# A change to a kernel

A Trainium2 kernel in raw Bass. Each change is traced through the code before it is run; then its result is given, and at the end why.

## The inputs

From the reference program:

~~~python
D_MODEL = 1024
BATCH = 1
SEQ = 256
DEPTH = 2
DEC_BATCH = 1
DEC_SEQ = 32
PAST_LEN = 512
CHUNK = 64
MIX_WIDTH = D_MODEL
C_CONV = MIX_WIDTH // 2
CONV_WIDTH = 31
N_HEADS = 8
HEAD_DIM = (MIX_WIDTH - C_CONV) // N_HEADS
ATT_WIDTH = N_HEADS * HEAD_DIM
N_IDX_HEADS = 8
IDX_DIM = 64
MAX_TOPK = 256
Q_BLOCK = 128
D_FF = 2816
ROPE_THETA = 10000.0
EPS = 1e-6
ATT_SCALE = HEAD_DIM ** -0.5
IDX_SCALE = IDX_DIM ** -0.5
IDX_HEAD_SCALE = N_IDX_HEADS ** -0.5
IN_COLS = 2 * C_CONV + 3 * ATT_WIDTH + N_IDX_HEADS * IDX_DIM + IDX_DIM + N_IDX_HEADS
kernel_name = 'hymba_conformer_dsa_stream_step'
_drawn_inputs = setup_inputs
def setup_inputs(seed: int = 0) -> dict:
    key = jax.random.key(seed)
    ks = jax.random.split(key, 24)
    f32 = jnp.float32
    def nrm(k, shape, scale):
        return jax.random.normal(k, shape, f32) * scale
    def gain(k, shape):
        return 1.0 + 0.02 * jax.random.normal(k, shape, f32)
    return {
        'x_prompt': nrm(ks[0], (BATCH, SEQ, D_MODEL), 1.0),
        'x_sample': nrm(ks[1], (DEC_BATCH, DEC_SEQ, D_MODEL), 1.0),
        'cache_k': nrm(ks[2], (DEPTH, DEC_BATCH, PAST_LEN, N_HEADS, HEAD_DIM), 1.0),
        'cache_v': nrm(ks[3], (DEPTH, DEC_BATCH, PAST_LEN, N_HEADS, HEAD_DIM), 1.0),
        'cache_kidx': nrm(ks[4], (DEPTH, DEC_BATCH, PAST_LEN, IDX_DIM), 1.0),
        'state_conv': nrm(ks[5], (DEPTH, DEC_BATCH, CONV_WIDTH - 1, C_CONV), 0.5),
        'ffn1_norm_pre': gain(ks[6], (DEPTH, D_MODEL)),
        'ffn1_norm_post': gain(ks[7], (DEPTH, D_MODEL)),
        'ffn1_w_up': nrm(ks[8], (DEPTH, D_MODEL, 2 * D_FF), D_MODEL ** -0.5),
        'ffn1_w_down': nrm(ks[9], (DEPTH, D_FF, D_MODEL), D_FF ** -0.5),
        'mix_norm_pre': gain(ks[10], (DEPTH, D_MODEL)),
        'mix_norm_post': gain(ks[11], (DEPTH, D_MODEL)),
        'w_in': nrm(ks[12], (DEPTH, D_MODEL, IN_COLS), D_MODEL ** -0.5),
        'conv_w': nrm(ks[13], (DEPTH, CONV_WIDTH, C_CONV), CONV_WIDTH ** -0.5),
        'conv_b': nrm(ks[14], (DEPTH, C_CONV), 0.02),
        'conv_ln_g': gain(ks[15], (DEPTH, C_CONV)),
        'conv_ln_b': nrm(ks[16], (DEPTH, C_CONV), 0.02),
        'w_out': nrm(ks[17], (DEPTH, MIX_WIDTH, D_MODEL), MIX_WIDTH ** -0.5),
        'ffn2_norm_pre': gain(ks[18], (DEPTH, D_MODEL)),
        'ffn2_norm_post': gain(ks[19], (DEPTH, D_MODEL)),
        'ffn2_w_up': nrm(ks[20], (DEPTH, D_MODEL, 2 * D_FF), D_MODEL ** -0.5),
        'ffn2_w_down': nrm(ks[21], (DEPTH, D_FF, D_MODEL), D_FF ** -0.5),
    }
def setup_inputs(seed=0):
    import zlib
    import numpy as np
    out = dict(_drawn_inputs(seed))
    spreads = {}
    factors = {'ffn2_norm_pre': 3.009, 'ffn2_norm_post': 3.907}
    for name, (base, spread) in spreads.items():
        noise = np.random.default_rng([zlib.crc32(name.encode()), seed]).standard_normal(out[name].shape)
        drawn = base * np.exp(spread * noise) if base else spread * noise
        out[name] = __import__('jax').numpy.asarray(drawn.astype(out[name].dtype))
    for name, factor in factors.items():
        out[name] = (out[name] * factor).astype(out[name].dtype)
    return out
~~~

## The kernel

This version passes the check below. Parts that the changes do not touch are left out, as marked.

~~~python
from contextlib import ExitStack
import numpy as np
import concourse.bass as bass
from concourse import mybir
F32 = mybir.dt.float32
F32R = mybir.dt.float32r
ALU = mybir.AluOpType
ACT = mybir.ActivationFunctionType
P = 128
D = 1024
SEQ = 256
DEC = 32
T = SEQ + DEC
PAST = 512
SKEYS = PAST + DEC
DEPTH = 2
DFF = 2816
KD = D // P
KF = DFF // P
CC = 512
CT = CC // P
TAPS = 31
HIST = TAPS - 1
HEADS = 8
HD = 64
CHUNK = 64
THETA = 10000.0
TOPK_P = min(256, SEQ // 4)
TOPK_S = min(256, SKEYS // 4)
EPS = 1e-6
STRIP = 256
NEG = -1.0e30
BARRED = -1.0e38
# ... lines 34 to 41 stand in the diff
WARM_UP = (512,) * 10
FILL = (512,) * 3
QI_COL = 5 * CC
KI_COL = QI_COL + CC
WIDX = HD + HEADS
EXT = HIST + SEQ + HIST + DEC
CO = EXT - HIST
SAMPLE_AT = SEQ + HIST
U_UP, U_DOWN, U_IN, U_OUT = 4 * UP_STEPS, 24, 24, 8
U_LAYER = 2 * (U_UP + U_DOWN) + U_IN + U_OUT
QUAD = P // 4
TQ = (TAPS + 3) // 4
GROUPS = CC // QUAD
SPAN = CO + 4 * (TQ - 1)
SPAN0 = (0, P, T - P)
KEEP_BUSY = 3
# ... lines 58 to 61 left out
QI, A, G, Q, K, V = 0, 4, 8, 12, 16, 20
# ... lines 63 to 66 left out
def gain(n, l, c):
    return (n * DEPTH + l) * KD + c
def cvec(n, l, ct):
    return 6 * DEPTH * KD + (n * DEPTH + l) * CT + ct
def build(nc, ins, consts, outs):
    (y_prompt, y_sample, prompt_k, prompt_v, prompt_ki, prompt_conv,
     sample_k, sample_v, sample_ki, sample_conv) = outs
    with ExitStack() as ctx:
# ... lines 75 to 77 left out
        at = [0]
        def sb(name, shape, dt=F32):
            size = int(np.prod(shape[1:])) * 4
            t = nc.alloc_sbuf_tensor_at(name, list(shape), dt, offset=BASE + at[0])
            at[0] += (size + 31) // 32 * 32
            assert at[0] <= SIZE - 64, (name, at[0])
            return t
# ... lines 85 to 100 left out
        shared_a = at[0]
        upd = sb("upd", [P, 2 * T])
        tail_at = at[0]
        sil = sb("sil", [P, 2 * T])
        gt = sb("gt", [P, 2 * T])
        g_at = at[0]
        ghi = sb("ghi", [P, KF * T], F32R)
        glo = sb("glo", [P, KF * T], F32R)
        g_end = at[0]
        proj_at = at[0]
        proj = sb("proj", [P, 24 * T])
        ident = sb("ident", [P, P])
# ... lines 113 to 117 left out
        tap4 = sb("tap4", [P, DEPTH * GROUPS * TQ])
# ... lines 119 to 135 left out
        at[0] = g_at
        kTs = sb("kTs", [P, 4, SKEYS])
        rel_at = at[0]
        relS = sb("relS", [P, 2, SKEYS])
        maskS = sb("maskS", [P, SKEYS])
        ropa_at = at[0]
        ropa = sb("ropa", [P, 3, T])
        ropb = sb("ropb", [P, 3, T])
        kc_at = at[0]
        kc = sb("kc", [P, 4, CC])
        at[0] = kc_at
        rep = [sb("rep0", [P, 4, 2, SPAN])]
        kc_end = at[0]
# ... lines 149 to 151 left out
        assert at[0] <= g_end, at[0] - g_end
        at[0] = g_at
        sqx = sb("sqx", [P, KD, T])
        at[0] = rel_at
        prob = sb("prob", [P, 2, SKEYS])
        at[0] = ropa_at
        probP = sb("probP", [P, 4, 384])
        assert at[0] <= kc_at
        at[0] = g_at
        pairT = sb("pairT", [P, 4, 384])
        assert at[0] <= rel_at
        at[0] = proj_at
        krow = sb("krow", [P, 3, CC])
        crow = sb("crow", [HIST, 2, CC])
        assert at[0] <= proj_at + Q * T * 4
        at[0] = proj_at + QI * T * 4
        rep.append(sb("rep1", [P, 4, 2, SPAN]))
        assert at[0] <= proj_at + Q * T * 4
        at[0] = proj_at + Q * T * 4
        kidx = sb("kidx", [P, 4, 2 * HD])
        wtail = sb("wtail", [P, KD, WIDX])
        assert at[0] <= proj_at + K * T * 4
        at[0] = proj_at + K * T * 4
        kiTs = sb("kiTs", [P, SKEYS])
        taprow = sb("taprow", [P, DEPTH, P])
        prow = sb("prow", [120, P])
        assert at[0] <= proj_at + V * T * 4
# ... lines 179 to 184 stand in the diff
        assert at[0] <= g_at
        at[0] = g_at
        xrow = sb("xrow", [P, 3, D])
        fill = sb("fill", [P, 512], F32R)
        gain0 = sb("gain0", [KD, P])
        par0 = sb("par0", [P, KD])
        sqx0 = sb("sqx0", [P, KD, T])
        assert at[0] <= g_end
        ps = ctx.enter_context(nc.psum_tensor("ps", [P, 8 * 512], F32))
        def bank(b, rows=slice(0, P), lo=0, n=T):
            return ps[rows, 512 * b + lo:512 * b + lo + n]
        const_in = sem("const_in")
        ident_in = sem("ident_in")
        taps_in = sem("taps_in")
        taps_T = sem("taps_T")
# ... lines 200 to 212 left out
        x_ready = sem("x_ready")
# ... lines 214 to 229 left out
        y_saved = sem("y_saved")
        acc_ready = sem("acc_ready")
        rcol_ready = sem("rcol_ready")
# ... lines 233 to 299 left out
        xT_done = sem("xT_done")
        xrow_ready = sem("xrow_ready")
        yrow_ready = sem("yrow_ready")
        y_out = sem("y_out")
# ... lines 304 to 312 left out
        def _(sp):
            def load(q, wait, src, n=8):
                sp.wait_ge(lo_ready, wait)
                sp.dma_start(raw[:, q, 0:n, :], src).then_inc(loaded[q], 16)
            def up_step(f, i):
                w = w_of[f % 2][0]
                u = ffn_unit(f)
                load(0, u + 4 * i - 2, strip_view(w, f // 2, 0, D, i * STRIP))
                load(1, u + 4 * i, strip_view(w, f // 2, 0, D, i * STRIP + DFF))
            def down_step(f, i):
                w = w_of[f % 2][1]
                u = ffn_unit(f) + U_UP
                for r in range(6):
                    d, part = divmod(r, 3)
                    load(r % 2, u + 12 * i + 2 * r - 2,
                         strip_view(w, f // 2, part * 8 * P, PARTS[part] * P, (2 * i + d) * STRIP), PARTS[part])
            def in_step(m, i, c0):
                u = mix_unit(m)
                load(0, u + 4 * i - 2, strip_view("w_in", m, 0, D, c0))
                load(1, u + 4 * i, strip_view("w_in", m, 0, D, c0 + STRIP))
            def replicate(b):
                for j in range(4):
                    for g in range(4):
                        sp.dma_start(rep[b][QUAD * j:QUAD * (j + 1), g, :, :],
                                     ext[QUAD * g:QUAD * (g + 1), 2 * b:2 * b + 2, j:j + SPAN]).then_inc(rep_in[b], 16)
            def x_block(b):
                cols = slice(2 * b * P, 2 * (b + 1) * P)
                sp.dma_start(xrow[:, 0:2, cols],
                             ins["x_prompt"][0, :, cols].rearrange("(j p) d -> p j d", p=P)).then_inc(xcol_in[b], 16)
            def first_unit(rel, signal):
                q, half = divmod(rel, 2)
                w = ins["ffn1_w_up"][0].rearrange("(k p) n -> p k n", p=P)
                sp.dma_start(raw[:, q, :, half * P:(half + 1) * P],
                             w[:, :, bass.ds(q * DFF + half * P, P)]).then_inc(signal, 16)
            for f in range(2 * DEPTH):
                if f == 0:
                    x_block(0)
                    sp.dma_start(xrow[0:DEC, 2, :], ins["x_sample"][0]).then_inc(x_in, 16)
# ... lines 351 to 357 left out
                    for n, name in enumerate(("ffn1_norm_pre", "ffn1_norm_post", "mix_norm_pre", "mix_norm_post",
                                              "ffn2_norm_pre", "ffn2_norm_post")):
                        r = gain(n, 0, 0)
                        sp.dma_start(prow[r:r + DEPTH * KD, :],
                                     ins[name].rearrange("l (c p) -> (l c) p", p=P)).then_inc(par_in, 16)
                    for n, name in enumerate(("conv_b", "conv_ln_g", "conv_ln_b")):
                        r = cvec(n, 0, 0)
                        sp.dma_start(prow[r:r + DEPTH * CT, :],
# ... lines 366 to 368 left out
                if f % 2:
                    m = f // 2
                    up_step(f, 1)
                    sp.wait_ge(crow_ready, 2 * m + 2)
                    sp.wait_ge(krow_ready, 3 * m + 3)
                    sp.dma_start(prompt_conv[m, 0], crow[:, 0, :]).then_inc(late_out, 16)
                    sp.dma_start(sample_conv[m, 0], crow[:, 1, :]).then_inc(late_out, 16)
                    sp.dma_start(prompt_k[m, 0].rearrange("(j p) h d -> p j (h d)", p=P), krow[:, 0:2, :]).then_inc(late_out, 16)
                    sp.dma_start(sample_k[m, 0].rearrange("p h d -> p (h d)"), krow[0:DEC, 2, :]).then_inc(late_out, 16)
                with sp.Fori(2 if f % 2 else 1, UP_STEPS) as i:
                    up_step(f, i)
                if f % 2 == 0:
# ... lines 381 to 383 left out
                    sp.wait_ge(lo_ready, ffn_unit(f) + U_UP - 2)
                    sp.dma_start(wtail[:], w_tail).then_inc(tail_in, 16)
                    sp.dma_start(kidx[:, :, 0:HD], kix).then_inc(kidx_in, 16)
                    sp.dma_start(kidx[:, :, HD:2 * HD], kix).then_inc(kidx_in, 16)
                    sp.dma_start(statein[:], ins["state_conv"][m, 0]).then_inc(state_in, 16)
                with sp.Fori(0, 2) as i:
                    down_step(f, i)
                if f % 2 == 0:
                    in_step(m, 0, QI_COL)
                    in_step(m, 1, 0)
                    sp.wait_ge(x_ready, 8 * (3 * m + 1) + 1)
                    sp.dma_start(kc[:], ins["cache_k"][m, 0].rearrange("(j p) h d -> p j (h d)", p=P)).then_inc(kc_in, 16)
                    sp.dma_start(vc[:], ins["cache_v"][m, 0].rearrange("(j p) h d -> p j (h d)", p=P)).then_inc(vc_in, 16)
                    with sp.Fori(2, 5) as i:
                        in_step(m, i, (i - 1) * 2 * STRIP)
                    sp.wait_ge(u_ready, 4 * m + 4)
                    sp.wait_ge(st_ready, m + 1)
                    sp.wait_ge(kcT_done, 4 * m + 4)
                    replicate(0)
                    in_step(m, 5, 4 * 2 * STRIP)
                    replicate(1)
                    u = mix_unit(m) + U_IN
                    for i in range(2):
                        for q in range(2):
                            load(q, u + 4 * i + 2 * q - 2, strip_view("w_out", m, 0, D, (2 * i + q) * STRIP))
                    sp.wait_ge(vrow_ready, 3 * m + 3)
                    sp.wait_ge(kirow_ready, m + 1)
                    sp.dma_start(prompt_v[m, 0].rearrange("(j p) h d -> p j (h d)", p=P), vrow[:, 0:2, :]).then_inc(rows_out, 16)
                    sp.dma_start(sample_v[m, 0].rearrange("p h d -> p (h d)"), vrow[0:DEC, 2, :]).then_inc(rows_out, 16)
                    sp.dma_start(prompt_ki[m, 0].rearrange("(j p) d -> p j d", p=P), kirow[:, 0:2, :]).then_inc(rows_out, 16)
                    sp.dma_start(sample_ki[m, 0], kirow[0:DEC, 2, :]).then_inc(rows_out, 16)
            for half in range(2):
                cols = slice(half * 512, (half + 1) * 512)
# ... lines 417 to 423 stand in the diff
        @block.scalar
        def _(act):
            n_chain = [0]
            def link(ins_):
                n_chain[0] += 1
                ins_.then_inc(act_chain, 1)
                act.wait_ge(act_chain, n_chain[0])
            def split_hi(unit, raw_slot, split_slot, half, raw_count, n=8, old=True):
                act.wait_ge(loaded[raw_slot], 16 * raw_count)
                if old:
                    act.wait_ge(w_used, unit - 3)
                act.activation(whi[:, split_slot, 0:n, :], raw[:, raw_slot, 0:n, half * P:(half + 1) * P],
                               ACT.Copy).then_inc(hi_ready, 1)
            def split_quad(u0, i, rel, down_raw=None, old=True):
                q, half = divmod(rel, 2)
                split_hi(u0 + 4 * i + rel, q, rel, half, u0 // 4 + i + 1, 8, old)
            def split_x(s, hq, g, between=None):
                for c in range(KD):
                    if between is not None:
                        between(c)
                    act.wait_ge(x_ready, 8 * s + c + 1)
                    act.activation(hh[:, c, :], x[:, c, :], ACT.Copy, scale=par[:, g + c:g + c + 1]).then_inc(hh_ready, 1)
                    act.activation(sqx[:, c, :], x[:, c, :], ACT.Square).then_inc(sq_ready, 1)
            def pre_root(s):
                act.wait_ge(sx_done, s + 1)
                act.activation(root[:], bank(6), ACT.Sqrt, bias=epsc[:, 0:1], scale=1.0 / D).then_inc(root_ready, 1)
            def post_root(s, half_step):
                k = 4.0 if half_step else 1.0
                act.wait_ge(ss_done, s + 1)
                act.activation(rcol[:], ps[:].rearrange("p (b n) -> p b n", b=8)[:, 5:8, 0], ACT.Sqrt,
                               bias=epsc[:, 1:2] if half_step else epsc[:, 0:1], scale=k / D).then_inc(root_ready, 1)
            def save_y(s, c, b, slot, unit, scale=1.0):
# ... lines 456 to 458 left out
                act.activation(y[:, bass.ds(c * T, T)], bank(b), ACT.Copy, scale=scale).then_inc(y_saved, 1)
            def sqrt_table():
                link(act.activation(stat[:, 80:81], epsc[:, 0:1], ACT.Sqrt))
            def ffn(f, s):
                u = ffn_unit(f)
                def up_step(i, first):
# ... lines 465 to 474 left out
                    for j in range(2):
                        split_quad(u + 4, i, 2 + j)
                        act.wait_ge(gt_ready, KF * f + 2 * i + j + 1)
                        act.activation(ghi[:, bass.ds((2 * i + j) * T, T)], gt[:, j * T:(j + 1) * T],
                                       ACT.Copy).then_inc(ghi_ready, 1)
# ... lines 480 to 482 left out
                if f == 0:
                    act.wait_ge(par_T, 2)
                    act.activation(par[:], bank(4, n=120), ACT.Copy).then_inc(par_ready, 1)
                    act.wait_ge(taps_T, 1)
                    act.activation(tap4[:], bank(5, n=DEPTH * GROUPS * TQ), ACT.Copy).then_inc(par_ready, 1)
                sqrt_table()
                ud = u + U_UP
                def last_hi_part(unit, half):
                    k = slice(4 * half, 4 * half + 4)
                    if half == 0:
                        act.wait_ge(loaded[1], 16 * (unit // 4 + 1))
                        act.wait_ge(w_used, unit - 3)
                    act.activation(whi[:, 3, k, :], raw[:, 1, k, P:2 * P],
                                   ACT.Copy).then_inc(hi_ready if half else last_hi, 1)
                def ahead(i, j, last):
                    jj = j + 4
                    if jj < 12:
                        r, half = divmod(jj, 2)
                        split_hi(ud + 12 * i + jj, r % 2, jj % 4, half, ud // 4 + 3 * i + r // 2 + 1, PARTS[r % 3])
                    elif not last and jj == 15 and i:
                        last_hi_part(ud + 12 * i + jj, 0)
# ... lines 504 to 509 stand in the diff
                            if j >= 4:
                                c = 4 * i + 2 * d + j - 4
                                g = gain(5, DEPTH - 1, c)
# ... lines 513 to 518 stand in the diff
                    act.activation(wthi[:], wtail[:], ACT.Copy).then_inc(tail_hi, 1)
                down_step(1, f == 2 * DEPTH - 1)
                post_root(s, True)
                if f < 2 * DEPTH - 1:
                    last_hi_part(u + U_UP + 27, 1)
            def save_rows(m, c):
                if c in (1, 2):
                    tt = c - 1
                    act.wait_ge(krow_T, 3 * m + tt + 1)
                    act.activation(krow[:, tt, :], bank(tt, n=CC), ACT.Copy).then_inc(krow_ready, 1)
                if c == 3:
                    act.wait_ge(krow_T, 3 * m + 3)
                    act.activation(krow[0:DEC, 2, :], bank(2, slice(64, 64 + DEC), n=CC), ACT.Copy).then_inc(krow_ready, 1)
                if c in (4, 5):
                    g = c - 4
                    act.wait_ge(crow_T, 2 * m + g + 1)
                    act.activation(crow[:, g, :], bank(2, slice(32 * g, 32 * g + HIST), n=CC), ACT.Copy).then_inc(crow_ready, 1)
            def save_cached(m, c):
# ... lines 537 to 539 left out
                act.activation(kiTs[:, 0:PAST], bank(7, n=PAST), ACT.Copy).then_inc(kiTs_ready, 1)
            def mixer(m, s):
                u = mix_unit(m)
                def save_proj(k, n):
                    act.wait_ge(w_used, u + k + 1)
                    act.activation(proj[:, k * T:(k + 1) * T], bank(PROJ_BANK[k // 4] + k % 4),
                                   ACT.Copy).then_inc(proj_saved, 1)
# ... lines 547 to 551 left out
                act.activation(wiT[HD:WIDX, :], bank(4, slice(HD, WIDX)), ACT.Copy).then_inc(tail_saved, 1)
# ... lines 553 to 558 left out
                act.activation(kiTs[:, PAST:SKEYS], kiT[:, SEQ:T], ACT.Copy).then_inc(kiTs_ready, 1)
# ... lines 560 to 574 left out
                act.activation(ext[:, :, HIST + SEQ:HIST + SEQ + HIST],
                               bank(4, n=CT * HIST).rearrange("p (c t) -> p c t", c=CT), ACT.Copy).then_inc(st_ready, 1)
                for n, hp in enumerate((1, 2, 3, 0)):
                    act.wait_ge(kcT_done, 4 * m + n + 1)
                    act.activation(kTs[:, hp, 0:PAST], bank(4 + hp, n=PAST), ACT.Copy).then_inc(kTs_ready, 1)
# ... lines 580 to 582 left out
                split_next(G)
                gate(0)
                split_next(G + 1)
                gate(1)
                split_next(G + 2)
                split_next(G + 3)
# ... lines 589 to 593 left out
                def save_sample_keys(hp):
                    act.wait_ge(rope_done, 13 * m + 9 + hp + 1)
                    act.activation(kTs[:, hp, PAST:SKEYS], proj[:, (K + hp) * T + SEQ:(K + hp + 1) * T],
                                   ACT.Copy).then_inc(kTs_ready, 1)
# ... lines 598 to 603 left out
                def save_conv(ct):
                    act.wait_ge(conv_done, 4 * m + ct + 1)
                    for src, dst, n in ((0, 0, SEQ), (SAMPLE_AT, SEQ, DEC)):
                        last = act.activation(y[:, ct * T + dst:ct * T + dst + n], bank(5 + 2 * (ct % 2), lo=src, n=n),
# ... lines 608 to 618 left out
                def save_pT(n):
                    act.wait_ge(pT_done, 10 * m + n + 1)
                    if n < 2:
                        act.activation(probT[:, n, 0:512], bank(0, n=512), ACT.Copy)
                        act.activation(probT[0:DEC, n, 512:640], bank(1, slice(0, DEC), n=P),
                                       ACT.Copy).then_inc(pT_ready, 1)
                    else:
                        if n >= 6:
                            act.wait_ge(pv_done, 10 * m + 3 * (n // 2) - 6)
                        act.activation(pairT[:, n % 4, :], bank(0, n=384), ACT.Copy).then_inc(pT_ready, 1)
                def save_att_sample():
                    act.wait_ge(pv_done, 10 * m + 4)
                    act.activation(y[:, 4 * T:8 * T].rearrange("p (c t) -> p c t", c=4)[:, :, SEQ:T],
                                   bank(3, n=P).rearrange("p (c t) -> p c t", c=4), ACT.Copy).then_inc(att_saved, 1)
                def save_att(hp):
                    act.wait_ge(pv_done, 10 * m + (3, 6, 8, 10)[hp])
                    act.activation(y[:, (4 + hp) * T:(4 + hp) * T + SEQ], bank(2 + hp % 2, n=SEQ),
                                   ACT.Copy).then_inc(att_saved, 1)
                    act.wait_ge(att_saved, 5 * m + 2 + hp)
                    act.activation(hh[:, 4 + hp, :], y[:, (4 + hp) * T:(5 + hp) * T], ACT.Copy).then_inc(hh_ready, 1)
# ... lines 639 to 653 left out
                for tt, (t0, k) in enumerate(TOK):
                    last = act.activation(kirow[0:k, tt, :], bank(0, slice(0, k), HD * tt, HD), ACT.Copy)
# ... lines 656 to 686 left out
                for ct in range(CT):
# ... lines 688 to 691 left out
                    act.activation(hh[:, ct, :], y[:, ct * T:(ct + 1) * T], ACT.Copy).then_inc(hh_ready, 1)
# ... lines 693 to 703 left out
            act.dma_start(ident[:], consts["ident"]).then_inc(ident_in, 16)
            def head_hh(c):
                act.wait_ge(x_ready, c + 1)
                act.activation(hh[:, c, :], x[:, c, :], ACT.Copy, scale=par0[:, c:c + 1]).then_inc(hh_ready, 1)
            def head_hi(rel, landed):
                q, half = divmod(rel, 2)
                act.wait_ge(landed, 16)
                act.activation(whi[:, rel, :, :], raw[:, q, :, half * P:(half + 1) * P], ACT.Copy).then_inc(hi_ready, 1)
            act.wait_ge(par_T, 1)
            act.activation(par0[:], bank(3, n=KD), ACT.Copy).then_inc(par_ready, 1)
# ... lines 714 to 717 left out
            for c in range(3, 5):
                head_hh(c)
            head_hi(1, loaded[0])
            for c in range(5, KD):
                head_hh(c)
            head_hi(2, up0_in)
            head_hi(3, loaded[1])
            for c in range(KD):
                act.activation(sqx0[:, c, :], x[:, c, :], ACT.Square).then_inc(sq_ready, 1)
            for l in range(DEPTH):
                if l:
                    split_x(3 * l, 4 * l, gain(0, l, 0))
                ffn(2 * l, 3 * l)
                split_x(3 * l + 1, 4 * l + 1, gain(2, l, 0), between=lambda c: save_cached(l, c))
                mixer(l, 3 * l + 1)
# ... lines 733 to 743 stand in the diff
            def link(ins_):
                n_chain[0] += 1
                ins_.then_inc(dve_chain, 1)
                dve.wait_ge(dve_chain, n_chain[0])
            def split_lo(unit, raw_slot, split_slot, half, n=8):
                dve.wait_ge(hi_ready, unit + 1)
                cols = slice(half * P, (half + 1) * P)
                dve.tensor_tensor(wlo[:, split_slot, 0:n, :], raw[:, raw_slot, 0:n, cols],
                                  whi[:, split_slot, 0:n, :].bitcast(F32), ALU.subtract).then_inc(lo_ready, 1)
            def split_quad(u0, i, rel):
                q, half = divmod(rel, 2)
                split_lo(u0 + 4 * i + rel, q, rel, half)
            def low_x(hq, g, c):
                dve.wait_ge(hh_ready, 8 * hq + c + 1)
                dve.scalar_tensor_tensor(out=hl[:, c, :], in0=x[:, c, :], scalar=par[:, g + c:g + c + 1],
# ... lines 759 to 783 left out
            def residual(s, g, hq_next, g_next, last=None):
# ... lines 785 to 787 left out
                dve.reciprocal(rcol[:], rcol[:]).then_inc(rcol_ready, 1)
# ... lines 789 to 792 left out
                dve.wait_ge(y_saved, 8 * s + 8)
                dve.wait_ge(rb_done, s + 1)
                chain = {}
                def gained(c):
                    if c >= 2:
                        dve.wait_ge(x_ready, 8 * (s + 1) + c - 1)
                    dve.scalar_tensor_tensor(out=upd[:, (c % 2) * T:(c % 2 + 1) * T], in0=y[:, c * T:(c + 1) * T],
                                             scalar=par[:, g + c:g + c + 1], in1=bank(6, lo=8),
# ... lines 801 to 803 left out
                def add(c):
                    dve.wait_ge(dve_chain, chain[c])
                    dve.tensor_tensor(x[:, c, :], x[:, c, :], upd[:, (c % 2) * T:(c % 2 + 1) * T],
                                      ALU.add).then_inc(x_ready, 1)
# ... lines 808 to 819 left out
            def ffn(f, s, g, hq_next, g_next):
# ... lines 821 to 855 left out
                def down_step(i, last):
                    for d in range(2):
                        for j in range(6):
# ... lines 859 to 862 left out
                            r, half = divmod(jj % 12, 2)
# ... lines 864 to 869 left out
                down_step(1, f == 2 * DEPTH - 1)
                last = None
                if f < 2 * DEPTH - 1:
                    last = (ffn_unit(f + 1) if f % 2 else mix_unit(f // 2), f + 1)
                residual(s, g, hq_next, g_next, last)
            def mixer(m, s, g, hq_next, g_next):
# ... lines 876 to 894 left out
                def glu_gate(k):
                    dve.wait_ge(w_used, u + G + k + 1)
                    dve.tensor_tensor(bank(k), bank(k), rinv[:], ALU.mult).then_inc(glu_r, 1)
                def glu_close(k):
# ... lines 899 to 903 left out
                    dve.tensor_tensor(ext[:, k, EXT - DEC:EXT], bank(k, lo=SEQ, n=DEC), a[:, SEQ:T],
# ... lines 905 to 940 left out
                dve.tensor_copy(rtok[:, 0:2], bank(1, lo=24, n=2))
                link(dve.tensor_copy(rtok[0:DEC, 2:3], bank(1, slice(0, DEC), 26, 1)))
                for tt, (t0, n) in enumerate(TOK):
                    last = dve.tensor_scalar(wrow[0:n, 8 * tt:8 * tt + 8], bank(1, slice(0, n), 8 * tt, 8),
                                             rtok[0:n, tt:tt + 1], rtok[0:n, tt:tt + 1], ALU.mult, ALU.mult)
# ... lines 946 to 952 left out
                for h in range(HEADS):
# ... lines 954 to 956 left out
                    for a, b, w0 in ((0, P, 0), (P, 384, 8)):
                        src = bank(INDEX_BANKS[h % 4], lo=a, n=b - a)
# ... lines 959 to 1034 left out
                for tt, (t0, n) in enumerate(TOK):
                    dve.wait_ge(vrow_T, 3 * m + tt + 1)
                    dve.tensor_scalar(vrow[0:n, tt, :], bank(1 + tt, slice(0, n), n=CC), rtok[0:n, tt:tt + 1], None,
# ... lines 1038 to 1054 left out
                def add_channels(half):
                    dve.wait_ge(yc_saved, 4 * m + 2 * half + 2)
                    dst = accx if half else acc
                    dve.tensor_tensor(dst[:], y[:, 2 * half * T:(2 * half + 1) * T],
                                      y[:, (2 * half + 1) * T:(2 * half + 2) * T], ALU.add).then_inc(yc_pair, 1)
                def add_deviations(half):
                    dve.wait_ge(csq_ready, 4 * m + 2 * half + 2)
                    dve.wait_ge(mu_done, m + 1)
                    dst = accx if half else acc
                    dve.tensor_tensor(dst[:], sq[:, 0, :], sq[:, 1, :], ALU.add).then_inc(csq_pair, 1)
# ... lines 1065 to 1101 left out
            def head_copy(c):
                dve.wait_ge(x_T, c + 1)
                dve.tensor_copy(x[:, c, :], bank(HEAD_BANK[c % 4])).then_inc(x_ready, 1)
            def head_hl(c):
                dve.wait_ge(hh_ready, c + 1)
                dve.wait_ge(x_ready, c + 1)
# ... lines 1108 to 1117 left out
            head_copy(4)
            head_hl(3)
            head_copy(5)
            split_quad(0, 0, 1)
            head_copy(6)
            head_hl(4)
            head_copy(7)
            for c in range(5, KD):
                head_hl(c)
            split_quad(0, 0, 2)
            split_quad(0, 0, 3)
            for l in range(DEPTH):
                ffn(2 * l, 3 * l, gain(1, l, 0), 4 * l + 1, gain(2, l, 0))
                mixer(l, 3 * l + 1, gain(3, l, 0), 4 * l + 3, gain(4, l, 0))
                following = (4 * l + 4, gain(0, l + 1, 0)) if l < DEPTH - 1 else (None, None)
                ffn(2 * l + 1, 3 * l + 2, gain(5, l, 0), *following)
# ... lines 1134 to 1140 stand in the diff
                                         in1=piece, op0=ALU.mult, op1=ALU.add).then_inc(yrow_ready, 1)
        @block.gpsimd
        def _(pool):
            def split_lo(unit, raw_slot, split_slot, half):
                pool.wait_ge(hi_ready, unit + 1)
                cols = slice(half * P, (half + 1) * P)
                pool.tensor_tensor(wlo[:, split_slot, :, :], raw[:, raw_slot, :, cols],
                                   whi[:, split_slot, :, :].bitcast(F32), ALU.subtract).then_inc(lo_ready, 1)
            def step(u0, i):
                for rel in range(4):
                    split_lo(u0 + 4 * i + rel, rel // 2, rel, rel % 2)
            pool.memset(taprow[:], 0.0).then_inc(taprow_zero, 1)
            pool.wait_ge(taprow_zero, 1)
            pool.wait_ge(lo_ready, 4)
            for l in range(DEPTH):
                for q in range(TQ):
# ... lines 1157 to 1160 left out
            for name, dst in (("swap", swap), ("cosT", cosT), ("sinT", sinT), ("stack", stack)):
                pool.dma_start(dst[:], consts[name]).then_inc(const_in, 16)
# ... lines 1163 to 1169 left out
            for m in range(DEPTH):
# ... lines 1171 to 1179 left out
                if m:
                    pool.wait_ge(rope_done, 13 * m)
                pool.tensor_tensor(cosR[:], cosT[:], rinv[:], ALU.mult).then_inc(cos_ready, 1)
                pool.tensor_tensor(sinR[:], sinT[:], rinv[:], ALU.mult).then_inc(cos_ready, 1)
                with pool.Fori(1, 6) as i:
                    step(u + 4, i)
                conv_weights(m, 2)
                conv_weights(m, 3)
        @block.tensor
        def _(pe):
            def triple(out, slot, k, hi, lo, start, stop):
                pe.matmul(out, wlo[:, slot, k, :], hi, start=start, stop=False)
                pe.matmul(out, whi[:, slot, k, :], lo, start=False, stop=False)
                return pe.matmul(out, whi[:, slot, k, :], hi, start=False, stop=stop)
            def sum_squares(s):
# ... lines 1195 to 1200 stand in the diff
                pe.wait_ge(ysq_ready, 8 * s + 8)
                for j, t0 in enumerate(SPAN0):
                    last = pe.matmul(bank(5 + j, n=1), ysq[:, T + t0:T + t0 + P], ones[:, 0:1], start=False, stop=True)
                last.then_inc(ss_done, 1)
                if s == 3 * DEPTH - 1:
                    return
                if rows is not None:
                    pe.wait_ge(y_saved, 8 * s + 7)
                    for tt, (t0, n) in enumerate(TOK):
                        for c in range(4):
                            o = (K + c) * T + t0
                            if tt < 2:
                                last = pe.transpose(bank(tt, slice(0, n), c * P, P), proj[:, o:o + n], ident[:])
                            else:
                                last = pe.matmul(bank(2, slice(64, 64 + n), c * P, P), proj[:, o:o + n], ident[:],
                                                 start=True, stop=True)
                        last.then_inc(krow_T, 1)
                pe.wait_ge(rcol_ready, s + 1)
                for j, t0 in enumerate(SPAN0):
                    last = pe.transpose(bank(6, lo=8 + t0, n=P), rcol[:, j:j + 1].to_broadcast([P, P]), ident[:])
                last.then_inc(rb_done, 1)
                if rows is not None:
                    for g, c0 in enumerate((SEQ, EXT - HIST)):
                        for ct in range(CT):
                            last = pe.matmul(bank(2, slice(32 * g, 32 * g + HIST), ct * P, P), ext[:, ct, c0:c0 + HIST], ident[:],
                                             start=True, stop=True)
                        last.then_inc(crow_T, 1)
                if cached is not None:
                    pe.wait_ge(kidx_in, 32 * (cached + 1))
                    for j in range(4):
                        last = pe.transpose(bank(7, n=P, lo=P * j), kidx[:, j, :], ident[:])
                    last.then_inc(kidx_T, 1)
                for _ in range(KEEP_BUSY):
                    pe.matmul(bank(5, n=P), ones[:], ident[:], start=True, stop=True)
# ... lines 1235 to 1267 left out
                            pe.wait_ge(hl_ready, 8 * hq + n + 1)
                        last = triple(bank(banks[rel]), rel, k, hh[:, k, :], hl[:, k, :], False, n == KD - 1)
                    last.then_inc(w_used, 1)
                    if rel == (3 if m is None else 2) and s is not None:
                        sum_squares(s)
            def up_step(f, i, second=False):
                u = ffn_unit(f)
                for rel in range(4):
                    if second and f % 2 and rel < 3:
                        if rel < 2:
                            pe.wait_ge(krow_ready, 3 * (f // 2) + rel + 1)
                        else:
                            pe.wait_ge(crow_ready, 2 * (f // 2) + 2)
                    pe.wait_ge(lo_ready, u + 4 * i + rel + 1)
                    if rel == 3 or not second:
                        pe.wait_ge(gr_ready if rel < 2 else up_ready, KF * f + 2 * i + rel % 2 - 1)
# ... lines 1284 to 1289 stand in the diff
                    for part in range(3):
                        for col in range(2):
                            j = 6 * d + 2 * part + col
                            pe.wait_ge(lo_ready, ud + 12 * i + j + 1)
                            if part == 0:
                                if first:
                                    pe.wait_ge(gr_ready if d == 0 else up_ready, KF * f + KF)
                                else:
# ... lines 1298 to 1303 stand in the diff
                                              glo[:, kk * T:(kk + 1) * T], kk == 0, kk == KF - 1)
                            last.then_inc(w_used, 1)
            def x_chunk(c):
                if c % 2 == 0:
                    pe.wait_ge(xcol_in[c // 2], 16)
                if c >= 4:
                    pe.wait_ge(x_ready, c - 3)
                for tt, (t0, n) in enumerate(TOK):
                    last = pe.transpose(bank(HEAD_BANK[c % 4], lo=t0, n=n), xrow[0:n, tt, c * P:(c + 1) * P], ident[0:n, 0:n])
                last.then_inc(x_T, 1)
            def keep_warm():
                for n in FILL:
                    pe.matmul(bank(7, n=n), fill[:, 0:P], fill[:, 0:n], start=True, stop=True)
            def head_step():
                banks = (4, 5, 7, 3)
                def part(rel, k):
# ... lines 1320 to 1326 left out
                for k in range(AHEAD):
                    part(0, k)
# ... lines 1329 to 1331 left out
                for k in range(AHEAD):
                    part(1, k)
                for k in range(AHEAD, KD):
                    for rel in range(2):
                        last = part(rel, k)
                        if k == KD - 1:
                            last.then_inc(w_used, 1)
                for rel in range(2, 4):
                    pe.wait_ge(lo_ready, rel + 1)
                    for k in range(KD):
                        last = part(rel, k)
                    last.then_inc(w_used, 1)
                sum_squares(0)
            def ffn(f, s, hq):
# ... lines 1346 to 1352 left out
                if f == 0:
                    pe.wait_ge(par_in, 16 * 9)
                    pe.transpose(bank(4, n=120), prow[:], ident[0:120, 0:120]).then_inc(par_T, 1)
                    pe.wait_ge(taps_in, 16 * TQ * DEPTH)
                    for l in range(DEPTH):
                        last = pe.transpose(bank(5, lo=l * P, n=P), taprow[:, l, :], ident[:])
# ... lines 1359 to 1362 left out
            def mixer(m, s, hq):
# ... lines 1364 to 1375 left out
                def index_logits(h0):
# ... lines 1377 to 1379 left out
                    for lo, n, keys in ((0, P, P), (P, SEQ, SEQ)):
                        for h in heads:
                            r = slice((h % 2) * HD, (h % 2 + 1) * HD)
                            q0 = (QI + h // 2) * T + lo
                            last = pe.matmul(bank(INDEX_BANKS[h % 4], lo=lo, n=n), proj[r, q0:q0 + P], kiT[r, 0:keys],
                                             start=True, stop=True)
                            if lo:
# ... lines 1387 to 1408 left out
                for half in range(2):
                    o = bank(5, slice(half * HD, (half + 1) * HD))
                    pe.matmul(o, ident[0:HD, 0:HD], ropa[0:HD, 0, :], start=True, stop=False)
# ... lines 1412 to 1422 left out
                for tt, (t0, n) in enumerate(TOK):
                    pe.transpose(bank(1, slice(0, n), 8 * tt, 8), wiT[HD:WIDX, t0:t0 + n], ident[HD:WIDX, HD:WIDX])
                    last = pe.matmul(bank(1, slice(0, n), 24 + tt, 1), rinv[HD:HD + 1, t0:t0 + n], ones[HD:HD + 1, 0:1],
# ... lines 1426 to 1446 left out
                for ct in range(CT):
                    last = pe.transpose(bank(4, lo=HIST * ct, n=HIST), statein[:, ct * P:(ct + 1) * P],
                                        ident[0:HIST, 0:HIST])
                last.then_inc(st_T, 1)
                pe.wait_ge(kc_in, 16 * (m + 1))
                for hp in (1, 2, 3, 0):
                    if hp == 0:
                        pe.wait_ge(st_ready, m + 1)
                    for j in range(4):
                        last = pe.transpose(bank(4 + hp, lo=j * P, n=P), kc[:, j, hp * P:(hp + 1) * P], ident[:])
                    last.then_inc(kcT_done, 1)
                for k in range(4):
                    pe.wait_ge(proj_saved, 8 * m + k + 1)
                    in_unit(G + k, k)
# ... lines 1461 to 1516 left out
                def logits_pair(n):
# ... lines 1518 to 1523 left out
                    for lo, keys in ((0, P), (P, SEQ)):
                        for odd in range(2):
                            r = slice(odd * HD, (odd + 1) * HD)
                            last = pe.matmul(bank(4 + 2 * odd, lo=lo, n=keys), proj[r, q0 + lo:q0 + lo + P], proj[r, k0:k0 + keys],
                                             start=True, stop=True)
                            if lo:
                                last.then_inc(s_done, 1)
                def turn(n):
# ... lines 1532 to 1535 left out
                    elif n < 4:
                        pe.wait_ge(pT_ready, 6 * m + min(n, 2))
                    elif n % 2:
# ... lines 1539 to 1541 left out
                    if n < 2:
                        for j in range(4):
                            pe.transpose(bank(0, lo=j * P, n=P), prob[:, n, j * P:(j + 1) * P], ident[:])
                        last = pe.transpose(bank(1, slice(0, DEC), n=P), prob[:, n, PAST:SKEYS], ident[:])
                    else:
                        for j in range(3):
                            last = pe.transpose(bank(n % 2, lo=j * P, n=P), probP[:, n % 4, j * P:(j + 1) * P], ident[:])
                    last.then_inc(pT_done, 1)
                def values(n):
# ... lines 1551 to 1568 left out
                    else:
# ... lines 1570 to 1575 left out
                        for lo, j, a0 in ((0, 0, 0), (P, 0, P), (P, 1, 2 * P)):
                            for odd in range(2):
                                r = slice(odd * HD, (odd + 1) * HD)
                                hc = slice((2 * hp + odd) * HD, (2 * hp + odd + 1) * HD)
                                last = pe.matmul(bank(b, r, lo, P), vrow[:, j, hc], pairT[:, (n + odd) % 4, a0:a0 + P],
# ... lines 1581 to 1594 left out
                for tt, (t0, n) in enumerate(TOK):
                    for c in range(4):
                        o = (V + c) * T + t0
                        last = pe.transpose(bank(1 + tt, slice(0, n), c * P, P), proj[:, o:o + n], ident[:])
                    last.then_inc(vrow_T, 1)
                for tt, (t0, k) in enumerate(TOK):
                    last = pe.transpose(bank(0, slice(0, k), HD * tt, HD), kiT[0:HD, t0:t0 + k], ident[0:HD, 0:HD])
# ... lines 1602 to 1635 left out
                for rel in range(4):
                    pe.wait_ge(lo_ready, uo + 4 + rel + 1)
                    for k in range(KD):
                        last = triple(bank(rel), rel, k, hh[:, k, :], hl[:, k, :], k == 0, k == KD - 1)
                    last.then_inc(w_used, 1)
                sum_y(s, rows=m)
            pe.wait_ge(zeros_ready, 1)
            for n in WARM_UP:
                pe.matmul(bank(7, n=n), fill[:, 0:P], fill[:, 0:n], start=True, stop=True)
            pe.wait_ge(ident_in, 16)
            pe.wait_ge(gain0_in, 16)
            pe.transpose(bank(3, n=KD), gain0[:], ident[0:KD, 0:KD]).then_inc(par_T, 1)
            pe.wait_ge(x_in, 16)
            pe.wait_ge(ms_ready, 1)
            for l in range(DEPTH):
                ffn(2 * l, 3 * l, 4 * l)
# ... lines 1652 to 1671 stand in the diff
                    o = (4 * half + c) * T + SPAN0[tt]
                    last = pe.transpose(bank(OUT_BANK_Y[n], lo=c * P, n=P), y[:, o:o + P], ident[:])
                last.then_inc(yT_done, 1)
_INS = ["x_prompt", "x_sample", "cache_k", "cache_v", "cache_kidx", "state_conv", "ffn1_norm_pre",
        "ffn1_norm_post", "ffn1_w_up", "ffn1_w_down", "mix_norm_pre", "mix_norm_post", "w_in", "conv_w", "conv_b",
        "conv_ln_g", "conv_ln_b", "w_out", "ffn2_norm_pre", "ffn2_norm_post", "ffn2_w_up", "ffn2_w_down"]
_OUTS = [(1, SEQ, D), (1, DEC, D), (DEPTH, 1, SEQ, HEADS, HD), (DEPTH, 1, SEQ, HEADS, HD), (DEPTH, 1, SEQ, HD),
         (DEPTH, 1, HIST, CC), (DEPTH, 1, DEC, HEADS, HD), (DEPTH, 1, DEC, HEADS, HD), (DEPTH, 1, DEC, HD),
         (DEPTH, 1, HIST, CC)]
def shape_constants():
    f = np.float32
    pos = np.concatenate([np.arange(SEQ), PAST + np.arange(DEC)]).astype(f)
    inv = (f(1.0) / (f(THETA) ** (np.arange(0, HD, 2).astype(f) / f(HD)))).astype(f)
    angle = (pos[:, None] * inv[None, :]).astype(f)
    half = np.arange(P) % (HD // 2)
# ... lines 1687 to 1692 left out
    return {"ident": np.eye(P, dtype=f), "swap": swap, "stack": np.tile(np.eye(DEC, dtype=f), (4, 1)),
# ... lines 1694 to 1711 left out
~~~

## The check

Each version is built for the chip and then run in the instruction-level simulator with its race detector on. The run must end, and the outputs must be finite and agree with the reference within bounds. A version can fail by a data race, a semaphore race, a deadlock, NaN or inf, wrong values, a read of memory that it has not written, or a refusal by the build. The simulator fills memory that was never written with NaN and refuses most reads of bytes that still belong to an earlier tile.

## Change 1, to the kernel above

~~~diff
--- before.py
+++ after.py
@@ -34,8 +34,8 @@
 TAKEN = -3.0e38
 assert TOPK_P % 8 == 0 and TOPK_S % 8 == 0
 TOK = [(0, 128), (128, 128), (256, 32)]
-OUT_BANK_X = (4, 0, 1, 4, 0, 1)
-OUT_BANK_Y = (2, 3, 5, 6, 7, 2)
+OUT_BANK_X = (4, 5, 6, 7, 4, 5)
+OUT_BANK_Y = (0, 1, 2, 3, 4, 0)
 UP_STEPS = DFF // STRIP
 HEAD_BANK = (0, 1, 2, 6)
 AHEAD = 4
@@ -179,6 +179,9 @@
         at[0] = proj_at + V * T * 4
         wthi = sb("wthi", [P, KD, WIDX], F32R)
         wtlo = sb("wtlo", [P, KD, WIDX], F32R)
+        assert at[0] <= proj_at + 24 * T * 4
+        at[0] = proj_at + G * T * 4
+        xout = sb("xout", [P, 3, D])
         assert at[0] <= proj_at + 24 * T * 4
         at[0] = shared_a
         probT = sb("probT", [P, 2, 640])
@@ -417,7 +420,7 @@
                 for tt, (t0, n) in enumerate(TOK):
                     sp.wait_ge(yrow_ready, 3 * half + tt + 1)
                     dst = y_prompt[0, t0:t0 + n, cols] if tt < 2 else y_sample[0, :, cols]
-                    sp.dma_start(dst, xrow[P - n:P, tt, cols]).then_inc(y_out, 16)
+                    sp.dma_start(dst, xout[P - n:P, tt, cols]).then_inc(y_out, 16)
             sp.wait_ge(y_out, 16 * 6)
             sp.wait_ge(rows_out, 16 * 4 * DEPTH)
             sp.wait_ge(late_out, 16 * 4 * DEPTH)
@@ -504,6 +507,11 @@
                     elif not last:
                         r, half = divmod(jj - 12, 2)
                         split_hi(ud + 12 * i + jj, r % 2, jj % 4, half, ud // 4 + 3 * i + 3 + r // 2 + 1, 8)
+                def save_x(n):
+                    half, tt = divmod(n, 3)
+                    act.wait_ge(xT_done, n + 1)
+                    act.activation(xout[:, tt, half * 512:(half + 1) * 512], bank(OUT_BANK_X[n], n=512),
+                                   ACT.Copy).then_inc(xrow_ready, 1)
                 def down_step(i, last):
                     for d in range(2):
                         for j in range(6):
@@ -513,6 +521,9 @@
                                 save_y(s, c, 2 * d + j - 4, j - 4, ud + 12 * i + 6 * d + j,
                                        par[:, g:g + 1] if f == 2 * DEPTH - 1 else 1.0)
                             ahead(i, 6 * d + j, last)
+                            if last and d:
+                                for n in ((0, 1), (2, 3), (), (), (4, 5), ())[j]:
+                                    save_x(n)
                 down_step(0, False)
                 if f % 2 == 0:
                     act.wait_ge(tail_in, 16 * (f // 2 + 1))
@@ -733,11 +744,6 @@
                 split_x(3 * l + 2, 4 * l + 3, gain(4, l, 0), between=lambda c: save_rows(l, c))
                 act.wait_ge(rows_out, 16 * 4 * (l + 1))
                 ffn(2 * l + 1, 3 * l + 2)
-            for n in range(6):
-                half, tt = divmod(n, 3)
-                act.wait_ge(xT_done, n + 1)
-                act.activation(xrow[:, tt, half * 512:(half + 1) * 512], bank(OUT_BANK_X[n], n=512),
-                               ACT.Copy).then_inc(xrow_ready, 1)
         @block.vector
         def _(dve):
             n_chain = [0]
@@ -1134,7 +1140,7 @@
             dve.wait_ge(rcol_ready, 3 * DEPTH)
             for n in range(6):
                 half, tt = divmod(n, 3)
-                piece = xrow[:, tt, half * 512:(half + 1) * 512]
+                piece = xout[:, tt, half * 512:(half + 1) * 512]
                 dve.wait_ge(yT_done, n + 1)
                 dve.wait_ge(xrow_ready, n + 1)
                 dve.scalar_tensor_tensor(out=piece, in0=bank(OUT_BANK_Y[n], n=512), scalar=rcol[:, tt:tt + 1],
@@ -1195,6 +1201,8 @@
                 pe.wait_ge(accx_ready, s + 1)
                 pe.matmul(bank(6), ones[:], accx[:], start=True, stop=True).then_inc(sx_done, 1)
             def sum_y(s, cached=None, rows=None):
+                if s == 3 * DEPTH - 1:
+                    pe.wait_ge(xrow_ready, 6)
                 pe.wait_ge(acc_ready, 9 * s + 9)
                 for j, t0 in enumerate(SPAN0):
                     pe.matmul(bank(5 + j, n=1), acc[:, t0:t0 + P], ones[:, 0:1], start=True, stop=False)
@@ -1284,6 +1292,16 @@
                     for k in range(KD):
                         last = triple(bank(rel), rel, k, hh[:, k, :], hl[:, k, :], k == 0, k == KD - 1)
                     last.then_inc(w_used, 1)
+            def turn_x(n):
+                half, tt = divmod(n, 3)
+                if n == 0:
+                    pe.wait_ge(x_ready, 8 * 3 * DEPTH)
+                elif n == 4:
+                    pe.wait_ge(xrow_ready, 2)
+                for c in range(4):
+                    last = pe.transpose(bank(OUT_BANK_X[n], lo=c * P, n=P),
+                                        x[:, 4 * half + c, SPAN0[tt]:SPAN0[tt] + P], ident[:])
+                last.then_inc(xT_done, 1)
             def down_step(f, s, i, first):
                 ud = ffn_unit(f) + U_UP
                 for d in range(2):
@@ -1298,6 +1316,9 @@
                                     pe.wait_ge(y_saved, 8 * s + 4 * i + 2 * d + col - 3)
                             if first and d == 0 and col == 0:
                                 pe.wait_ge(glo_ready, KF * f + 8 * part + PARTS[part])
+                            if f == 2 * DEPTH - 1 and i and d and col == 0:
+                                for n in ((0, 1, 2, 3), (4, 5), ())[part]:
+                                    turn_x(n)
                             for k in range(PARTS[part]):
                                 kk = 8 * part + k
                                 last = triple(bank(2 * d + col), j % 4, k, ghi[:, kk * T:(kk + 1) * T],
@@ -1652,20 +1673,12 @@
                 mixer(l, 3 * l + 1, 4 * l + 1)
                 ffn(2 * l + 1, 3 * l + 2, 4 * l + 3)
             s = 3 * DEPTH - 1
-            pe.wait_ge(x_ready, 8 * 3 * DEPTH)
             for n in range(6):
                 half, tt = divmod(n, 3)
-                if n >= 3:
-                    pe.wait_ge(xrow_ready, n - 2)
-                else:
-                    pe.wait_ge(y_saved, 8 * s + 6)
-                for c in range(4):
-                    last = pe.transpose(bank(OUT_BANK_X[n], lo=c * P, n=P), x[:, 4 * half + c, SPAN0[tt]:SPAN0[tt] + P], ident[:])
-                last.then_inc(xT_done, 1)
                 if n == 0:
+                    pe.wait_ge(y_saved, 8 * s + 7)
+                elif n == 3:
                     pe.wait_ge(y_saved, 8 * s + 8)
-                elif n == 2:
-                    pe.wait_ge(rcol_ready, s + 1)
                 elif n == 5:
                     pe.wait_ge(yrow_ready, 1)
                 for c in range(4):
~~~

### Trace

1. Hunks in order.
- `OUT_BANK_X` becomes (4,5,6,7,4,5) and `OUT_BANK_Y` becomes (0,1,2,3,4,0).
- `xout` [P,3,D] is added at `proj_at + G * T * 4`.
- The SP output DMA reads `xout` in place of `xrow`.
- ACT gains `save_x(n)`: waits `xT_done`, copies a bank into `xout`, increments `xrow_ready`. It is called in the last down step, and the old tail loop is removed.
- DVE's `piece` is in `xout`.
- PE `sum_y` for s=5 waits `xrow_ready` 6.
- PE gains `turn_x(n)`, called in the last down step at i=1, d=1.
- The final PE loop keeps only the y transposes, with waits on `y_saved` and `yrow_ready`.

2. Deadlock question: can PE and ACT block each other in d=1? PE at j=6 runs turn_x(0..3) before the matmuls. turn_x(0) needs `x_ready` 48. The head gives 8 and residuals s=0..4 give 40, all before ffn 3, so it is met. ACT at d=1, j=0 first runs `ahead(1, 6, True)`: jj=10, and `w_used >= unit - 3` asks that unit 6 of this step is done. PE finishes that unit without needing `xrow_ready`. ACT then runs save_x(0) and save_x(1).

3. PE units 8 and 9 are part 1. At col 0 turn_x(4) waits `xrow_ready` 2, which step 2 supplies. The data PE needs for unit 7 was split ahead. ACT at j=1 runs jj=11, waits for unit 7, then runs save_x(2), save_x(3). At j=2 and j=3 jj is 12 and 13 with `last` true, so nothing is split. At j=4 `save_y` for c=6 precedes save_x(4) and save_x(5), whose `xT_done` 5 and 6 came in part 1. `sum_y` waits 6, and PE has by then finished unit 11. No cycle closes.

4. PSUM during the down step: matmuls use `bank(2 * d + col)`, banks 0 to 3. The x transposes use 4 to 7. Earlier readers of banks 4, 5 and 7 are up-phase gate and up reads, which the first down step waits out with `gr_ready`/`up_ready` at KF*f+KF. Bank 6 was read by residual s=4 before `x_ready` 48, and by `pre_root` ahead of the gates. Second uses of banks 4 and 5 come after `xrow_ready` 2, which covers saves of n=0 and n=1. `sum_y` writes banks 5 to 7 after `xrow_ready` 6. The banks close.

5. The y transposes: `sum_y(s=5)` returns early. Banks 0 and 1 held chunks 4 and 5, banks 2 and 3 held chunks 6 and 7. n=0..2 follow `y_saved` 8s+7, so banks 0, 1, 2 are free and y chunks 0..3 are written. n=3 follows 8s+8, freeing bank 3 and giving chunks 4..7. n=4 uses bank 4, drained by `xrow_ready` 6. n=5 uses bank 0, and `yrow_ready` 1 says that DVE finished with it. `post_root` reads banks 5 to 7, which no y transpose now touches, so the removed `rcol_ready` wait is not missed.

6. Values: `save_x` copies half*4+c columns of x, and `piece` adds y times rcol on the same tt and half. DVE waits `xrow_ready` n+1 and SP waits `yrow_ready` 3*half+tt+1. Rows `P - n:P` of the third block at token 160 give tokens 256..287. All written by this order, under the name `xout`. Each transpose group is 4*128 = 512 columns, one bank. ACT reading PSUM and writing SBUF is legal.

7. Space of `xout`: one unit of proj is 288*4 = 1152 bytes. G starts at 9216; size 3*1024*4 = 12288; end 21504, under 27648. The assert passes. It does not touch ghi/glo, which the last down matmuls still read; `xrow` did.

8. Who else owns proj bytes 9216..21504 in ffn 3? `kidx` and `wtail` (13824 on) are loaded only in even f, and their readers are finished. Proj K columns (18432 on) are read by the `krow_T` transposes; ACT waited for those in `save_rows`. `rep1` and the conv operands belong to mixer 1, and its conv results precede residual s=4. `krow` is 3*512*4 = 6144 bytes at 0..6144, clear of `xout`.

9. `crow` is allocated right after `krow`: [HIST, 2, CC], 2*512*4 = 4096 bytes, so 6144..10240. Its assert allows it up to Q (13824), so it passes G at 9216. `crow[:, 1, :]` occupies 8192..10240 on partitions 0..29. `xout[:, 0, 0:512]` occupies 9216..11264 on all partitions. The two share 9216..10240, the upper 256 columns of the sample convolution row.

10. Who reads `crow` late? In f=3, after `up_step(f, 1)`, SP issues `sp.dma_start(sample_conv[m, 0], crow[:, 1, :]).then_inc(late_out, 16)`. The write is save_x(0) on ACT in the last down step. Does a wait order them? The printed wait for this round is `sp.wait_ge(late_out, 16 * 4 * DEPTH)`, at the end of SP, after the output DMAs. ACT's printed waits before save_x(0) are on `loaded`, `w_used`, `xT_done` and `rows_out`; `rows_out` counts only vrow and kirow. PE's `turn_x` waits on `x_ready`, and its `crow_ready` wait concerns ACT's write of crow, not the DMA's read.

11. Could the later weight loads on SP's queue stand for completion? ACT waits `loaded` for many DMAs issued after the crow one. The Trainium skill's DMA page ("DMA: Bandwidth & Descriptors") states that completion is not FIFO per issuing engine, and that the ordering available is the DMA's own completion semaphore. crow has 30 partitions, so it uses other engine counts than a 128-partition load; one semaphore says nothing about the other. In time the read is long over, yet no happens-before edge exists.

12. Left-out ACT lines in `ffn` (465-474, 480-482) and the mixer could hold a `late_out` wait. The mixer of m=1 needs only 64, the first layer's DMAs, before it overwrites proj; the second layer's four DMAs are issued inside ffn 3, and in the earlier code nothing after them rewrote those bytes. So no printed line closes this one.

13. Weighing: waits, banks and values hold together. The one open access is ACT's first `xout` write over the tail of `crow` against the `sample_conv[1]` DMA, ordered only by `late_out`, which no printed line on ACT or PE consumes. The forecast is a data race on SBUF. The remaining doubt is a hidden wait or a detector that takes the queue's order as completion.

Verdict before the run: it fails with a data race (chance of passing: 27 in 100).

### Result

The version passed the check. It also gave the right result on a Trainium2 chip.

## Why change 1 passed

A near version failed with a data race:

~~~text
PsumBankConflict: PSUM bank conflict (core 0): PE WRITE(ps) and the earlier Activation READ(ps) both use PSUM bank 5, partitions 0-31, and nothing orders them: the earlier instruction is Activation instruction #935 and engine PE is only synchronized with Activation instructions through #932.
Prior Instruction I-2316 : ACT Activation wait:S[xT_done]>=6 out=[dt.float32@xout_117_set+2560:[[3072, 128], [1, 512]]] in=[dt.float32@ps_set+2560:[[4096, 128], [1, 512]], 0, 1, 0] func=ActivationFunctionType.Copy  update:S[xrow_ready]++1
[cut]
~~~

From that version to this one:

~~~diff
--- before.py
+++ after.py
@@ -1202,4 +1202,6 @@
                 pe.matmul(bank(6), ones[:], accx[:], start=True, stop=True).then_inc(sx_done, 1)
             def sum_y(s, cached=None, rows=None):
+                if s == 3 * DEPTH - 1:
+                    pe.wait_ge(xrow_ready, 6)
                 pe.wait_ge(acc_ready, 9 * s + 9)
                 for j, t0 in enumerate(SPAN0):
~~~

The change moves the x transposes and `save_x` ahead of `sum_y(5)`, so banks 5, 6 and 7 are reused. `sum_y` writes `bank(5 + j, n=1)`, while `save_x` reads 4 to 7 and again 4 and 5. `pe.wait_ge(xrow_ready, 6)` keeps this right, because each increment rides on an ACT copy and the sixth is the last.

The near version lacks exactly those two lines. Its message names ACT reading bank 5 after `xT_done` 6, into `xout` at element 2560 = 2*1024 + 512, which is `save_x(5)`, against a PE write. That write is likely the first column matmul of `sum_y`. PE's other waits reached ACT only through #932, and the read is #935. Before the change the x transposes followed `sum_y`.

The other tight place is `xout` over `crow` bytes 9216..10240. The `sample_conv` DMA is issued on SP before the down-step loads of ffn 3. It has 30 rows, so k is 15, on the lowest-numbered engines; a `raw` load spans 128 partitions, k 16. The DMA page says a later completion guarantees that earlier descriptors of that engine's queue have finished reading. ACT takes the full count of such loads in `split_hi` before `save_x(0)`. Which edge the simulator counts is not shown.

The trace in hindsight. The forecast was wrong. Step 11 failed: it said crow "uses other engine counts than a 128-partition load; one semaphore says nothing about the other". It applied the page's warning, a later k = 1 DMA after an earlier k = 16 one, without working out k here. With 30 rows the earlier DMA has k 15, and the later `raw` load has k 16, so every engine used by the first also posts for the second. The access at risk was also only a read of `crow`, and the page guarantees finished reads in that order. `act.wait_ge(loaded[raw_slot], 16 * raw_count)` before the last down step was printed, and `load` waits on `lo_ready` before reusing its slot.

Step 10's list of ACT's printed waits was incomplete, since `gt_ready`, `x_ready`, `sx_done` and others are printed too, but it already held `loaded`. So step 12's "no printed line closes this one" and step 13's "one open access", "ordered only by `late_out`", fall with step 11. The overlap in step 9 is correctly counted. Steps 3 to 5 close the banks, including the one the near version lost. The passing version has no second fault.

To carry over. When a new write reuses bytes that an earlier DMA reads, work out k for that DMA and for later DMAs of the same issuing queue that the writer waits on: a later full count covers the earlier read where its engines include the earlier one's. When transposes move ahead of a reduction in the same PSUM banks, check that the reduction waits for the last evacuation.
